# A change to a kernel

A Trainium2 kernel in Tile for eight cores. Each change is traced through the code before it is run; then its result is given, and at the end why.

## The inputs

From the reference program:

~~~python
D_MODEL = 2048
BATCH = 1
SEQ = 1024
DEPTH = 1
MIX_W = D_MODEL
ATT_W = MIX_W // 2
HEAD_DIM = 128
N_ATT_HEADS = ATT_W // HEAD_DIM
CONV_W = MIX_W // 4
CONV_TAPS = 3
POOL_W = MIX_W - ATT_W - CONV_W
POOL_WINDOWS = (2, 4, 8, 16)
POOL_GROUP = POOL_W // len(POOL_WINDOWS)
Q_BLOCK = 128
LN_EPS = 1e-5
DEEPNORM_ALPHA = (2 * DEPTH) ** 0.25
DEEPNORM_BETA = (8 * DEPTH) ** -0.25
IN_WIDTHS = (ATT_W, ATT_W, ATT_W, ATT_W, N_ATT_HEADS,
             CONV_W, CONV_W, CONV_W, CONV_W, POOL_W, POOL_W)
IN_W = sum(IN_WIDTHS)
IN_SPLITS = tuple(sum(IN_WIDTHS[:i + 1]) for i in range(len(IN_WIDTHS) - 1))
kernel_name = "hybrid_fox_shortconv_pool_deepnorm"
_drawn_inputs = setup_float32
def setup_float32(seed: int = 0) -> dict:
    key = jax.random.key(0)
    ks = jax.random.split(key, 10)
    x = jax.random.normal(ks[0], (BATCH, SEQ, D_MODEL), jnp.float32)
    w_in = jax.random.normal(ks[1], (DEPTH, D_MODEL, IN_W), jnp.float32) * D_MODEL ** -0.5
    b_f = jax.random.uniform(ks[2], (DEPTH, N_ATT_HEADS), jnp.float32, 1.0, 4.0)
    conv_w = jax.random.normal(ks[3], (DEPTH, CONV_TAPS, CONV_W), jnp.float32) * CONV_TAPS ** -0.5
    pool_w = jax.random.normal(ks[4], (DEPTH, len(POOL_WINDOWS), POOL_GROUP, POOL_GROUP),
                               jnp.float32) * POOL_GROUP ** -0.5
    pool_scale = 1.0 + 0.1 * jax.random.normal(ks[5], (DEPTH, POOL_W), jnp.float32)
    w_out = jax.random.normal(ks[6], (DEPTH, MIX_W, D_MODEL), jnp.float32) * (
        MIX_W ** -0.5 * DEEPNORM_BETA)
    ln_g = 1.0 + 0.1 * jax.random.normal(ks[7], (DEPTH, D_MODEL), jnp.float32)
    ln_b = 0.02 * jax.random.normal(ks[8], (DEPTH, D_MODEL), jnp.float32)
    return {"x": x, "w_in": w_in, "b_f": b_f, "conv_w": conv_w, "pool_w": pool_w,
            "pool_scale": pool_scale, "w_out": w_out, "ln_g": ln_g, "ln_b": ln_b}
def setup_float32(seed=0):
    import zlib
    import numpy as np
    out = dict(_drawn_inputs(seed))
    spreads = {}
    factors = {'pool_scale': 4.361, 'ln_b': 2.873}
    for name, (base, spread) in spreads.items():
        noise = np.random.default_rng([zlib.crc32(name.encode()), seed]).standard_normal(out[name].shape)
        drawn = base * np.exp(spread * noise) if base else spread * noise
        out[name] = __import__('jax').numpy.asarray(drawn.astype(out[name].dtype))
    for name, factor in factors.items():
        out[name] = (out[name] * factor).astype(out[name].dtype)
    return out
def setup_inputs():
    return {k: jnp.asarray(v).astype(jnp.bfloat16) for k, v in setup_float32(0).items()}
~~~

## The kernel

This version passes the check below.

~~~python
import numpy as np
import ml_dtypes
import concourse.bass as bass
import concourse.tile as tile
from concourse import mybir
from concourse.libnrt import (
    TRN2_NUM_CORES_PER_NODE,
    PhysicalAddress,
    get_dma_mask_from_physical,
    logical_to_physical_core_id,
)
BF = mybir.dt.bfloat16
F32 = mybir.dt.float32
ALU = mybir.AluOpType
ACTF = mybir.ActivationFunctionType
ALPHA = 2.0 ** 0.25
SCALE = 128 ** -0.5
NEG = -1.0e30
def input_shard_spec():
    return {}
def _tables():
    bf = ml_dtypes.bfloat16
    idt = np.arange(128)
    ident = np.eye(128, dtype=np.float32)
    upper = (idt[:, None] <= idt[None, :]).astype(np.float32)
    cb = np.concatenate([ident, upper, np.ones((128, 128), np.float32)], 1).astype(bf)
    mask = np.where(idt[None, :] <= idt[:, None], 0.0, NEG).astype(np.float32)
    group = (idt[:, None] % 32 == idt[None, :] % 32).astype(np.float32) * 0.25
    cf = np.concatenate([mask, group], 1).astype(np.float32)
    band = np.zeros((8, 128, 3, 128), np.float32)
    tp = idt[:, None]
    t = idt[None, :]
    for r in range(8):
        w = (2, 4, 8, 16)[r // 2]
        inw = (tp <= t) & (tp > t - w)
        band[r, :, 0] = inw / np.minimum(t + 1, w) - (tp == t)
        band[r, :, 1] = inw / float(w) - (tp == t)
        band[r, :, 2] = ((tp - 128) > t - w) / float(w)
    return cb, cf, band.reshape(8, 128, 384).astype(bf)
def kernel(tc, ins, outs):
    nc = tc.nc
    x, w_in, w_out = ins["x"], ins["w_in"], ins["w_out"]
    out = outs[0]
    cb_np, cf_np, band_np = _tables()
    cb_d = nc.inline_tensor(cb_np, name="cb_tab")
    cf_d = nc.inline_tensor(cf_np, name="cf_tab")
    band_d = nc.inline_tensor(band_np, name="band_tab")
    nc.scalar.preload_act_table_set("natural_log_exp_and_others")
    ps = nc.sync.partition_id()
    def mm(*a, **k):
        return tc.keep_in_program_order(nc.tensor.matmul(*a, **k))
    def tp(*a, **k):
        return tc.keep_in_program_order(nc.tensor.transpose(*a, **k))
    pa = nc.scalar.partition_id()
    w3 = w_in[0].rearrange("(k p) n -> p k n", p=128)
    with (
        tc.sbuf_pool(name="over", bufs=1) as ovp,
        tc.tile_pool(name="dr", bufs=1, space=bass.MemoryType.DRAM) as drp,
        tc.sbuf_pool(name="const", bufs=1) as cpool,
        tc.sbuf_pool(name="work", bufs=2) as wp,
        tc.psum_pool(name="ps", bufs=1) as pp,
    ):
        yrA = [cpool.tile([128, 8, 32], BF, name=f"yrA{p}") for p in range(4)]
        yrB = [cpool.tile([128, 8, 32], BF, name=f"yrB{p}") for p in range(4)]
        ysA = [cpool.tile([128, 8, 32], BF, name=f"ysA{p}") for p in range(4)]
        ysB = [cpool.tile([128, 8, 32], BF, name=f"ysB{p}") for p in range(4)]
        og = [drp.tile([256, 2048], BF, name=f"og{p}") for p in range(2)]
        ogs = [None, None] + [cpool.tile([128, 8, 512], BF, name=f"ogs{p}") for p in (2, 3)]
        for t in ogs[2:]:
            nc.gpsimd.memset(t[:], 0.0)
        xn = [cpool.tile([128, 16, 256], BF, name=f"xn{p}") for p in range(4)]
        osrc = [cpool.tile([128, 512], BF, name=f"osrc{p}") for p in range(4)]
        xs = [ovp.tile([128, 2048], BF, name=f"xs{b}", offset=b * 4096) for b in range(8)]
        wpu = ovp.tile([128, 16, 128], BF, name="wpu", offset=32768)
        wpuT = ovp.tile([128, 16, 128], BF, name="wpuT", offset=32768 + 4096)
        wo = [ovp.tile([128, 8, 2048], BF, name="wo0", offset=0), ovp.tile([128, 8, 2048], BF, name="wo1", offset=32768)]
        cb = cpool.tile([128, 384], BF, name="cb")
        cf = cpool.tile([128, 256], F32, name="cf")
        wnat = cpool.tile([128, 16, 385], BF, name="wnat")
        wq = cpool.tile([128, 16, 128], BF, name="wq")
        wk = cpool.tile([128, 16, 128], BF, name="wk")
        wc1 = cpool.tile([128, 16, 128], BF, name="wc1")
        wc2 = cpool.tile([128, 16, 128], BF, name="wc2")
        pw = cpool.tile([128, 64], BF, name="pw")
        psc = cpool.tile([128, 64], BF, name="psc")
        bf_t = cpool.tile([128, 1], BF, name="bf_t")
        band = cpool.tile([128, 384], BF, name="band")
        cw = cpool.tile([128, 3], BF, name="cw")
        xres = cpool.tile([128, 4, 512], BF, name="xres")
        gb = cpool.tile([128, 2, 512], BF, name="gb")
        ident, upper, ones = cb[:, 0:128], cb[:, 128:256], cb[:, 256:384]
        maskt, grp = cf[:, 0:128], cf[:, 128:256]
        def ldx(eng, b):
            eng.dma_start(out=xs[b][:], in_=x[0, b * 128:(b + 1) * 128, :])
        warm = ovp.tile([128, 512], BF, name="warm", offset=40960)
        nc.vector.memset(warm[:], 0.0)
        nc.scalar.dma_start(out=cb[:], in_=cb_d[:, :])
        ldx(nc.sync, 0)
        ldx(nc.sync, 1)
        nc.scalar.dma_start(out=wk[:], in_=w3[:, :, bass.ds(pa * 128 + 1024, 128)])
        ldx(nc.sync, 2)
        ldx(nc.sync, 3)
        nc.scalar.dma_start(out=wq[:], in_=w3[:, :, bass.ds(pa * 128, 128)])
        nc.sync.dma_start(out=wc1[:, :, 0:64], in_=w3[:, :, bass.ds(ps * 64 + 4616, 64)])
        nc.sync.dma_start(out=wc1[:, :, 64:128], in_=w3[:, :, bass.ds(ps * 64 + 4104, 64)])
        nc.sync.dma_start(out=wpu[:], in_=w3[:, :, bass.ds((ps // 2) * 128 + 6152, 128)])
        nc.sync.dma_start(out=pw[:], in_=ins["pool_w"][0, bass.ds(ps // 2, 1), :, bass.ds((ps % 2) * 64, 64)].rearrange("g c d -> (g c) d"))
        nc.sync.dma_start(out=psc[:], in_=ins["pool_scale"][0:1, bass.ds(ps * 64, 64)].broadcast_to([128, 64]))
        nc.sync.dma_start(out=wc2[:, :, 0:64], in_=w3[:, :, bass.ds(ps * 64 + 5128, 64)])
        nc.sync.dma_start(out=wc2[:, :, 64:128], in_=w3[:, :, bass.ds(ps * 64 + 5640, 64)])
        nc.sync.dma_start(out=cw[64:128, :], in_=ins["conv_w"][0, :, bass.ds(ps * 64, 64)].rearrange("j c -> c j"))
        nc.sync.dma_start(out=wnat[:, :, 0:128], in_=w3[:, :, bass.ds(ps * 128 + 2048, 128)])
        nc.sync.dma_start(out=wnat[:, :, 192:256], in_=w3[:, :, bass.ds(ps * 64 + 6664, 64)])
        nc.sync.dma_start(out=wnat[:, :, 384:385], in_=w3[:, :, bass.ds(ps + 4096, 1)])
        nc.sync.dma_start(out=wnat[:, :, 256:384], in_=w3[:, :, bass.ds(ps * 128 + 3072, 128)])
        nc.sync.dma_start(out=bf_t[:], in_=ins["b_f"][0:1, bass.ds(ps, 1)].broadcast_to([128, 1]))
        nc.sync.dma_start(out=cf[:], in_=cf_d[:, :])
        nc.sync.dma_start(out=band[:], in_=band_d[bass.ds(ps, 1), :, :].rearrange("r p c -> (r p) c"))
        for b in range(4, 8):
            ldx(nc.sync, b)
        wo_att = w_out[0, 0:1024, :].rearrange("(r p) n -> p r n", p=128)
        wo_cv = w_out[0, 1024:1536, :].rearrange("(r p) n -> p r n", p=64)
        wo_pl = w_out[0, 1536:2048, :].rearrange("(r p) n -> p r n", p=64)
        xv = x[0].rearrange("(p ri) d -> ri p d", p=4)
        qT = cpool.tile([128, 1024], BF, name="qT")
        kT = cpool.tile([128, 1024], BF, name="kT")
        nat = cpool.tile([128, 8, 192], BF, name="nat")
        ncb = cpool.tile([128, 1024], F32, name="ncb")
        uT = cpool.tile([128, 1026], BF, name="uT")
        nc.vector.memset(uT[64:128, 0:2], 0.0)
        epst = cpool.tile([128, 1], F32, name="epst")
        nc.vector.memset(epst[:], 1e-5)
        onet = cpool.tile([128, 1], F32, name="onet")
        nc.vector.memset(onet[:], 1.0)
        cwf = cpool.tile([128, 3], F32, name="cwf")
        bfn = cpool.tile([128, 1], F32, name="bfn")
        with tc.collective(
            replica_groups=[list(range(8))],
            shared_outs=[t[:] for t in yrA + yrB + og + ogs[2:]],
            sems=12,
        ) as cc:
            def tr(b):
                p, hb = b // 2, b % 2
                for h in range(2):
                    pt = pp.tile([128, 8, 128], BF, name=f"xtp{b}_{h}", tag="pp", bufs=3)
                    for k in range(8):
                        tp(pt[:, k, :], xs[b][:, (h * 8 + k) * 128:(h * 8 + k + 1) * 128], ident)
                    dst = xn[p][:, h * 8:(h + 1) * 8, hb * 128:(hb + 1) * 128]
                    if h == 0:
                        nc.vector.tensor_copy(dst, pt[:])
                    else:
                        nc.scalar.copy(dst, pt[:])
            def foldT():
                pws = cpool.tile([128, 64], BF, name="pws")
                nc.vector.tensor_mul(pws[:], pw[:], psc[:])
                for h in range(2):
                    pt = pp.tile([128, 8, 128], BF, name=f"wpt{h}", tag="pp", bufs=3)
                    for k in range(8):
                        tp(pt[:, k, :], wpu[:, h * 8 + k, :], ident)
                    if h == 0:
                        nc.vector.tensor_copy(wpuT[:, 0:8], pt[:])
                    else:
                        nc.scalar.copy(wpuT[:, 8:16], pt[:])
                return pws
            def foldM(pws):
                for h in range(2):
                    pw_ps = pp.tile([128, 8, 64], F32, name=f"pwps{h}", tag="pp", bufs=3)
                    for k in range(8):
                        mm(pw_ps[:, k, :], lhsT=wpuT[:, h * 8 + k, :], rhs=pws[:], start=True, stop=True)
                    if h == 0:
                        nc.vector.tensor_copy(wnat[:, h * 8:(h + 1) * 8, 128:192], pw_ps[:])
                    else:
                        nc.scalar.copy(wnat[:, h * 8:(h + 1) * 8, 128:192], pw_ps[:])
                nc.vector.tensor_copy(bfn[:], bf_t[:])
            def silu(dst, e, g, one):
                nc.scalar.activation(e, g, ACTF.Exp, scale=-1.0)
                nc.scalar.activation(e, e, ACTF.Ln, bias=one)
                nc.scalar.activation(e, e, ACTF.Exp, scale=-1.0)
                nc.vector.tensor_mul(dst, g, e)
            ncds, sgps, uhs, yps = {}, {}, {}, {}
            def nat_mm(b):
                p, hb = b // 2, b % 2
                acc = pp.tile([128, 512], F32, name=f"nat{b}", tag="pp", bufs=3)
                for k in range(16):
                    mm(acc[:, 0:385], lhsT=xn[p][:, k, hb * 128:hb * 128 + 128], rhs=wnat[:, k, :],
                                     start=(k == 0), stop=(k == 15))
                z = wp.tile([128, 1], F32, name="z")
                nc.vector.tensor_add(z[:], acc[:, 384:385], bfn[:])
                za = wp.tile([128, 1], F32, name="za")
                nc.vector.scalar_tensor_tensor(za[:], z[:], -1.0, z[:], ALU.mult, ALU.min)
                nc.scalar.activation(za[:], za[:], ACTF.Exp)
                nc.scalar.activation(za[:], za[:], ACTF.Ln, bias=onet[:])
                eg = wp.tile([128, 192], F32, name="eg")
                sgp = wp.tile([128, 192], BF, name="sgp", bufs=4)
                nc.scalar.copy(nat[:, b, :], acc[:, 0:192])
                silu(sgp[:], eg[:], acc[:, 192:384], onet[:])
                sgps[b] = sgp
                nl = wp.tile([128, 1], F32, name="nl")
                nc.vector.tensor_scalar(nl[:], z[:], -1.0, 0.0, ALU.mult, ALU.max)
                nc.vector.tensor_add(nl[:], nl[:], za[:])
                hi = wp.tile([128, 1], BF, name="hi")
                nc.vector.tensor_copy(hi[:], nl[:])
                hif = wp.tile([128, 1], F32, name="hif")
                nc.vector.tensor_copy(hif[:], hi[:])
                lo = wp.tile([128, 1], F32, name="lo")
                nc.vector.tensor_sub(lo[:], nl[:], hif[:])
                uh = wp.tile([128, 2, 128], BF, name="uh", bufs=3)
                nc.vector.tensor_scalar(uh[:, 0], upper, hif[:], None, ALU.mult)
                nc.vector.tensor_scalar(uh[:, 1], upper, lo[:], None, ALU.mult)
                uhs[b] = uh
            def nat_p0(b):
                uh = uhs[b]
                cps = pp.tile([128, 512], F32, name=f"cps{b}", tag="sm", bufs=2)
                mm(cps[:, 0:128], lhsT=ones, rhs=uh[:, 0], start=True, stop=False)
                mm(cps[:, 0:128], lhsT=ones, rhs=uh[:, 1], start=False, stop=True)
                sl = slice(b * 128, (b + 1) * 128)
                if b == 0:
                    nc.vector.tensor_copy(ncb[:, sl], cps[:, 0:128])
                else:
                    nc.vector.tensor_scalar(ncb[:, sl], cps[:, 0:128], ncb[:, b * 128 - 1:b * 128], None, ALU.add)
                ncd = wp.tile([128, 128], F32, name="ncd", bufs=4)
                nc.vector.tensor_add(ncd[:], ncb[:, sl], maskt)
                ncds[b] = ncd
                zp = pp.tile([128, 512], F32, name=f"zp{b}", tag="sm", bufs=2)
                bd = band[:, 0:128] if b == 0 else band[:, 128:256]
                mm(zp[:, 0:64], lhsT=bd, rhs=nat[:, b, 128:192], start=True, stop=(b == 0))
                if b > 0:
                    mm(zp[:, 0:64], lhsT=band[:, 256:384], rhs=nat[:, b - 1, 128:192], start=False, stop=True)
                yp = wp.tile([128, 64], BF, name="yp", bufs=3)
                nc.vector.tensor_mul(yp[:], zp[:, 0:64], sgps[b][:, 0:64])
                yps[b] = yp
            def nat_p1(b):
                p, hb = b // 2, b % 2
                ypt = pp.tile([128, 1024], BF, name=f"ypt{b}", tag="sm", bufs=2)
                tp(ypt[0:64, 0:128], yps[b][:], ident)
                nc.scalar.copy(ysB[p][0:64, hb * 4:hb * 4 + 4, :], ypt[0:64, 0:128].rearrange("c (s i) -> c s i", s=4))
            def tproj(p, w, name):
                acc = pp.tile([128, 512], F32, name=f"{name}{p}", tag="pp", bufs=3)
                for k in range(16):
                    mm(acc[:, 0:256], lhsT=w[:, k, :], rhs=xn[p][:, k, :], start=(k == 0), stop=(k == 15))
                return acc
            def pk(p):
                acc = tproj(p, wk, "k")
                nc.scalar.copy(kT[:, p * 256:(p + 1) * 256], acc[:, 0:256])
            def pq(p):
                acc = tproj(p, wq, "q")
                nc.scalar.mul(qT[:, p * 256:(p + 1) * 256], acc[:, 0:256], SCALE)
            c1s = {}
            def pc1(p):
                a1 = tproj(p, wc1, "c1")
                c1 = wp.tile([128, 256], F32, name="c1s", bufs=2)
                nc.scalar.copy(c1[:], a1[:, 0:256])
                if p == 0:
                    nc.vector.tensor_copy(cwf[64:128, :], cw[64:128, :])
                c1s[p] = c1
            def pc2(p):
                c1 = c1s[p]
                a2 = tproj(p, wc2, "c2")
                ec = wp.tile([128, 256], F32, name="ec", bufs=1)
                tg = wp.tile([128, 256], F32, name="tg", bufs=1)
                silu(tg[64:128], ec[64:128], a2[64:128, 0:256], onet[64:128])
                o = p * 256
                nc.vector.tensor_mul(uT[64:128, o + 2:o + 258], a2[0:64, 0:256], c1[0:64, :])
                nc.vector.tensor_mul(tg[64:128], tg[64:128], c1[64:128, :])
                yc = wp.tile([128, 256], F32, name="yc", bufs=1)
                nc.vector.tensor_scalar(yc[64:128], uT[64:128, o:o + 256], cwf[64:128, 0:1], None, ALU.mult)
                for j in (1, 2):
                    nc.vector.scalar_tensor_tensor(yc[64:128], uT[64:128, o + j:o + j + 256], cwf[64:128, j:j + 1], yc[64:128],
                                                   ALU.mult, ALU.add)
                nc.vector.tensor_mul(ysB[p][64:128, :, :], yc[64:128].rearrange("c (s i) -> c s i", s=8),
                                     tg[64:128].rearrange("c (s i) -> c s i", s=8))
            prs, rrs, pTs, yas = {}, {}, {}, {}
            def a1(b):
                nk = (b + 1) * 128
                s_ps = pp.tile([128, 1024], F32, name=f"s{b}", tag="s", bufs=1)
                for c0 in range(0, nk, 512):
                    c1 = min(nk, c0 + 512)
                    mm(s_ps[:, c0:c1], lhsT=qT[:, b * 128:(b + 1) * 128], rhs=kT[:, c0:c1], start=True, stop=True)
                s_sb = wp.tile([128, 1024], F32, name="ssb")
                mx = wp.tile([128, 2], F32, name="mx")
                if b > 0:
                    nc.vector.tensor_tensor_reduce(s_sb[:, 0:b * 128], s_ps[:, 0:b * 128], ncb[:, 0:b * 128], 1.0, NEG,
                                                   ALU.add, ALU.max, mx[:, 0:1])
                nc.vector.tensor_tensor_reduce(s_sb[:, b * 128:nk], s_ps[:, b * 128:nk], ncds[b][:], 1.0,
                                               mx[:, 0:1] if b > 0 else NEG, ALU.add, ALU.max, mx[:, 1:2])
                nm = wp.tile([128, 1], F32, name="nm")
                nc.vector.tensor_scalar(nm[:], mx[:, 1:2], -1.0, None, ALU.mult)
                pr = wp.tile([128, 1024], BF, name="pr")
                rs = wp.tile([128, 1], F32, name="rs")
                nc.scalar.activation(pr[:, 0:nk], s_sb[:, 0:nk], ACTF.Exp, bias=nm[:], accum_out=rs[:])
                rr = wp.tile([128, 1], F32, name="rr", bufs=3)
                nc.vector.reciprocal(rr[:], rs[:])
                prs[b], rrs[b] = pr, rr
            def a2(b):
                pr = prs[b]
                pT = wp.tile([128, 8, 128], BF, name="pT")
                t_ps = pp.tile([128, 8, 128], BF, name=f"pt{b}", tag="pt", bufs=1)
                for j in range(b + 1):
                    tp(t_ps[:, j, :], pr[:, j * 128:(j + 1) * 128], ident)
                n0 = (2 * b + 4) // 3
                nc.vector.tensor_copy(pT[:, 0:n0], t_ps[:, 0:n0])
                if n0 <= b:
                    nc.scalar.copy(pT[:, n0:b + 1], t_ps[:, n0:b + 1])
                pTs[b] = pT
            def a3(b):
                pT = pTs[b]
                yv = pp.tile([128, 512], F32, name=f"yv{b}", tag="sm", bufs=2)
                for j in range(b + 1):
                    mm(yv[:, 0:128], lhsT=pT[:, j, :], rhs=nat[:, j, 0:128], start=(j == 0), stop=(j == b))
                ya = wp.tile([128, 128], BF, name="ya")
                nc.vector.scalar_tensor_tensor(ya[:], yv[:, 0:128], rrs[b][:], sgps[b][:, 64:192], ALU.mult, ALU.mult)
                yas[b] = ya
            def a4(b):
                p, hb = b // 2, b % 2
                yat = pp.tile([128, 1024], BF, name=f"yat{b}", tag="sm", bufs=2)
                tp(yat[:, 0:128], yas[b][:], ident)
                nc.scalar.copy(ysA[p][:, hb * 4:hb * 4 + 4, :], yat[:, 0:128].rearrange("c (s i) -> c s i", s=4))
            incs = {}
            def send(dst, src, slot):
                incs[slot] = cc.remote_dma_broadcast_einops(dst[:], src[:], remote_sem=cc.sems[slot], rearrange="R p S c -> S p R c")
            def sB(p):
                send(yrB[p], ysB[p], 4 + p)
            def sA(p):
                send(yrA[p], ysA[p], p)
            accs = {}
            def opm(p, a):
                yr = (yrA, yrB)[a][p]
                slot = a * 4 + p
                cc.wait_inc(cc.sems[slot], incs[slot], acquire=[yr[:]])
                if a == 1:
                    accs[p] = pp.tile([128, 512], F32, name=f"op{p}", tag="pp", bufs=3)
                acc = accs[p]
                for r in range(8):
                    for j in range(4):
                        mm(acc[j * 32:(j + 1) * 32, :], lhsT=yr[:, r, :],
                                         rhs=wo[a][:, r, j * 512:(j + 1) * 512],
                                         start=(a == 1 and r == 0), stop=(a == 0 and r == 7), tile_position=(0, j * 32))
            mvs = {}
            def lna(p):
                acc = accs[p]
                zt = wp.tile([128, 512], F32, name="zt")
                nc.vector.scalar_tensor_tensor(zt[:], xres[:, p, :], ALPHA, acc[:], ALU.mult, ALU.add)
                st = wp.tile([128, 6], F32, name="st")
                nc.vector.bn_stats(st[:], zt[:])
                mv = wp.tile([128, 3], F32, name="mv")
                nc.vector.bn_aggr(mv[:, 0:2], st[:])
                nc.vector.tensor_mul(mv[:, 2:3], mv[:, 0:1], mv[:, 0:1])
                mvs[p] = (zt, mv)
            def lnb(p):
                zt, mv = mvs[p]
                gp = pp.tile([128, 512], F32, name=f"gp{p}", tag="sm", bufs=2)
                mm(gp[:, 0:3], lhsT=grp, rhs=mv[:], start=True, stop=True)
                gs = wp.tile([128, 4], F32, name="gs")
                nc.vector.tensor_copy(gs[:, 0:3], gp[:, 0:3])
                nc.vector.tensor_add(gs[:, 1:2], gs[:, 1:2], gs[:, 2:3])
                nc.vector.tensor_mul(gs[:, 3:4], gs[:, 0:1], gs[:, 0:1])
                nc.vector.tensor_sub(gs[:, 1:2], gs[:, 1:2], gs[:, 3:4])
                rstd = wp.tile([128, 1], F32, name="rstd")
                nc.scalar.activation(rstd[:], gs[:, 1:2], ACTF.Ln, bias=epst[:])
                nc.scalar.activation(rstd[:], rstd[:], ACTF.Exp, scale=-0.5)
                nc.vector.scalar_tensor_tensor(zt[:], zt[:], gs[:, 0:1], gb[:, 0, :], ALU.subtract, ALU.mult)
                nc.vector.scalar_tensor_tensor(osrc[p][:], zt[:], rstd[:], gb[:, 1, :], ALU.mult, ALU.add)
                if p == 0:
                    gather(0)
            def gather(p):
                if p < 2:
                    incs[8 + p] = cc.remote_dma_broadcast_einops(og[p][:], osrc[p][:], remote_sem=cc.sems[8 + p],
                                                         repeat="R (j i) c -> S (R i) (j c)", sizes=dict(j=4))
                    return
                for arm in tc.SwitchCoreId([mybir.EngineType.Pool], n=2 * TRN2_NUM_CORES_PER_NODE):
                    first = arm.logical - arm.logical % 8
                    chip = [logical_to_physical_core_id(first + r, arm.node_id_4, trn_type="TRN2") for r in range(8)]
                    root = PhysicalAddress.from_phys(chip[0])
                    rank = arm.logical % 8
                    cc.remote_dma(ogs[p][:, rank, :], osrc[p][:], remote_sem=cc.sems[8 + p], pid=root.pnc, routing_id=root.rid,
                                  dma_engine_mask=get_dma_mask_from_physical(chip[rank], chip[0]))
                    if rank == 0:
                        n = sum(bin(get_dma_mask_from_physical(c, chip[0])).count("1") for c in chip)
                        cc.wait_inc(cc.sems[8 + p], n, acquire=[ogs[p][:]])
            def store(p):
                dst = og[p][:] if p < 2 else ogs[p][:]
                if p < 2:
                    cc.wait_inc(cc.sems[8 + p], incs[8 + p], acquire=[dst])
                if p < 2:
                    nc.sync.dma_start(out=out[0, p * 256:(p + 1) * 256, :], in_=dst)
                else:
                    for j in range(4):
                        (nc.sync, nc.scalar)[j % 2].dma_start(
                            out=out[0, p * 256:(p + 1) * 256, j * 512:(j + 1) * 512].rearrange("(r i) c -> i r c", i=32),
                            in_=ogs[p][j * 32:(j + 1) * 32])
            def late_loads():
                for j in range(4):
                    nc.sync.dma_start(out=xres[j * 32:(j + 1) * 32], in_=xv[bass.ds(ps * 32, 32), :, j * 512:(j + 1) * 512])
                    nc.sync.dma_start(out=gb[j * 32:(j + 1) * 32, 0, :], in_=ins["ln_g"][0:1, j * 512:(j + 1) * 512].broadcast_to([32, 512]))
                    nc.sync.dma_start(out=gb[j * 32:(j + 1) * 32, 1, :], in_=ins["ln_b"][0:1, j * 512:(j + 1) * 512].broadcast_to([32, 512]))
                for q in range(4):
                    sl = slice(q * 2, q * 2 + 2)
                    nc.sync.dma_start(out=wo[1][0:64, sl], in_=wo_pl[:, sl])
                    nc.sync.dma_start(out=wo[1][64:128, sl], in_=wo_cv[:, sl])
                for q in range(4):
                    sl = slice(q * 2, q * 2 + 2)
                    nc.sync.dma_start(out=wo[0][:, sl], in_=wo_att[:, sl])
            wps = pp.tile([128, 512], F32, name="wps", tag="pp", bufs=3)
            for _ in range(14):
                mm(wps[:], lhsT=warm[:, 0:128], rhs=warm[:], start=True, stop=True)
            tr(0); tr(1); pk(0); tr(2); tr(3); pk(1); pq(0); pq(1)
            pc1(0); pws = foldT(); pc1(1); pc2(0); foldM(pws); pc2(1)
            nat_mm(0); nat_mm(1); nat_p0(0); a1(0); tr(4); nat_mm(2)
            nat_p0(1); nat_p1(0); a1(1); a2(0); tr(5); nat_mm(3)
            nat_p0(2); nat_p1(1); a3(0); a2(1); a1(2)
            late_loads()
            pk(2); a4(0); sB(0); a3(1); nat_p0(3); nat_p1(2); a2(2)
            tr(6); a4(1); sA(0); a1(3); nat_p1(3); sB(1); a3(2)
            tr(7)
            pq(2); a4(2); a2(3)
            nat_mm(4); a3(3)
            nat_mm(5); a4(3); sA(1); nat_p0(4); a1(4)
            pc1(2); nat_p0(5); nat_p1(4); a2(4); a1(5)
            pc2(2); nat_p1(5); a3(4); a2(5); sB(2)
            pk(3); a4(4); a3(5)
            pq(3); a4(5); sA(2)
            opm(0, 1); opm(0, 0); lna(0)
            nat_mm(6); lnb(0); store(0); nat_mm(7); nat_p0(6); a1(6)
            opm(1, 1); nat_p0(7); nat_p1(6); a2(6); a1(7)
            opm(1, 0); nat_p1(7); a3(6); lna(1)
            pc1(3); a2(7); a4(6)
            pc2(3); a3(7); sB(3); lnb(1)
            opm(2, 1); a4(7); sA(3); gather(1); store(1)
            opm(2, 0); lna(2)
            opm(3, 1); lnb(2); opm(3, 0)
            gather(2)
            store(2)
            lna(3); lnb(3)
            gather(3)
            store(3)
~~~

## The check

Each version is built for the chip and then run in the instruction-level simulator with its race detector on. The run must end, and the outputs must be finite and agree with the reference within bounds. A version can fail by a data race, a semaphore race, a deadlock, NaN or inf, wrong values, a read of memory that it has not written, or a refusal by the build. The simulator fills memory that was never written with NaN and refuses most reads of bytes that still belong to an earlier tile. Tile gives a tile its slot at its first write; tiles of one tag take their slots in the order in which the code first writes them, while other ready work may be reordered; a deadlock over slots is found when the kernel is built.

## Change 1, to the kernel above

~~~diff
--- before.py
+++ after.py
@@ -51,11 +51,10 @@
         return tc.keep_in_program_order(nc.tensor.matmul(*a, **k))
     def tp(*a, **k):
         return tc.keep_in_program_order(nc.tensor.transpose(*a, **k))
-    pa = nc.scalar.partition_id()
     w3 = w_in[0].rearrange("(k p) n -> p k n", p=128)
     with (
         tc.sbuf_pool(name="over", bufs=1) as ovp,
-        tc.tile_pool(name="dr", bufs=1, space=bass.MemoryType.DRAM) as drp,
+        tc.sbuf_pool(name="over2", bufs=1) as xp2,
         tc.sbuf_pool(name="const", bufs=1) as cpool,
         tc.sbuf_pool(name="work", bufs=2) as wp,
         tc.psum_pool(name="ps", bufs=1) as pp,
@@ -64,23 +63,22 @@
         yrB = [cpool.tile([128, 8, 32], BF, name=f"yrB{p}") for p in range(4)]
         ysA = [cpool.tile([128, 8, 32], BF, name=f"ysA{p}") for p in range(4)]
         ysB = [cpool.tile([128, 8, 32], BF, name=f"ysB{p}") for p in range(4)]
-        og = [drp.tile([256, 2048], BF, name=f"og{p}") for p in range(2)]
-        ogs = [None, None] + [cpool.tile([128, 8, 512], BF, name=f"ogs{p}") for p in (2, 3)]
-        for t in ogs[2:]:
-            nc.gpsimd.memset(t[:], 0.0)
-        xn = [cpool.tile([128, 16, 256], BF, name=f"xn{p}") for p in range(4)]
+        xn = [xp2.tile([128, 16, 256], BF, name=f"xn{p}", offset=p * 8192) for p in range(2)]
+        xg = cpool.tile([128, 8, 8, 128], BF, name="xg")
+        xsrc = cpool.tile([128, 8, 128], BF, name="xsrc")
         osrc = [cpool.tile([128, 512], BF, name=f"osrc{p}") for p in range(4)]
-        xs = [ovp.tile([128, 2048], BF, name=f"xs{b}", offset=b * 4096) for b in range(8)]
+        xs = [ovp.tile([128, 2048], BF, name=f"xs{b}", offset=b * 4096) for b in range(4)]
+        xs_own = ovp.tile([128, 1024], BF, name="xs_own", offset=16384)
         wpu = ovp.tile([128, 16, 128], BF, name="wpu", offset=32768)
         wpuT = ovp.tile([128, 16, 128], BF, name="wpuT", offset=32768 + 4096)
         wo = [ovp.tile([128, 8, 2048], BF, name="wo0", offset=0), ovp.tile([128, 8, 2048], BF, name="wo1", offset=32768)]
         cb = cpool.tile([128, 384], BF, name="cb")
         cf = cpool.tile([128, 256], F32, name="cf")
         wnat = cpool.tile([128, 16, 385], BF, name="wnat")
-        wq = cpool.tile([128, 16, 128], BF, name="wq")
-        wk = cpool.tile([128, 16, 128], BF, name="wk")
-        wc1 = cpool.tile([128, 16, 128], BF, name="wc1")
-        wc2 = cpool.tile([128, 16, 128], BF, name="wc2")
+        wq = xp2.tile([128, 16, 128], BF, name="wq", offset=20480)
+        wk = xp2.tile([128, 16, 128], BF, name="wk", offset=16384)
+        wc1 = xp2.tile([128, 16, 128], BF, name="wc1", offset=24576)
+        wc2 = xp2.tile([128, 16, 128], BF, name="wc2", offset=28672)
         pw = cpool.tile([128, 64], BF, name="pw")
         psc = cpool.tile([128, 64], BF, name="psc")
         bf_t = cpool.tile([128, 1], BF, name="bf_t")
@@ -97,10 +95,11 @@
         nc.scalar.dma_start(out=cb[:], in_=cb_d[:, :])
         ldx(nc.sync, 0)
         ldx(nc.sync, 1)
-        nc.scalar.dma_start(out=wk[:], in_=w3[:, :, bass.ds(pa * 128 + 1024, 128)])
+        nc.sync.dma_start(out=wk[:], in_=w3[:, :, bass.ds(ps * 128 + 1024, 128)])
         ldx(nc.sync, 2)
         ldx(nc.sync, 3)
-        nc.scalar.dma_start(out=wq[:], in_=w3[:, :, bass.ds(pa * 128, 128)])
+        nc.sync.dma_start(out=xs_own[:], in_=x[0, bass.ds((ps // 2) * 128 + 512, 128), bass.ds((ps % 2) * 1024, 1024)])
+        nc.sync.dma_start(out=wq[:], in_=w3[:, :, bass.ds(ps * 128, 128)])
         nc.sync.dma_start(out=wc1[:, :, 0:64], in_=w3[:, :, bass.ds(ps * 64 + 4616, 64)])
         nc.sync.dma_start(out=wc1[:, :, 64:128], in_=w3[:, :, bass.ds(ps * 64 + 4104, 64)])
         nc.sync.dma_start(out=wpu[:], in_=w3[:, :, bass.ds((ps // 2) * 128 + 6152, 128)])
@@ -116,8 +115,6 @@
         nc.sync.dma_start(out=bf_t[:], in_=ins["b_f"][0:1, bass.ds(ps, 1)].broadcast_to([128, 1]))
         nc.sync.dma_start(out=cf[:], in_=cf_d[:, :])
         nc.sync.dma_start(out=band[:], in_=band_d[bass.ds(ps, 1), :, :].rearrange("r p c -> (r p) c"))
-        for b in range(4, 8):
-            ldx(nc.sync, b)
         wo_att = w_out[0, 0:1024, :].rearrange("(r p) n -> p r n", p=128)
         wo_cv = w_out[0, 1024:1536, :].rearrange("(r p) n -> p r n", p=64)
         wo_pl = w_out[0, 1536:2048, :].rearrange("(r p) n -> p r n", p=64)
@@ -136,9 +133,26 @@
         bfn = cpool.tile([128, 1], F32, name="bfn")
         with tc.collective(
             replica_groups=[list(range(8))],
-            shared_outs=[t[:] for t in yrA + yrB + og + ogs[2:]],
-            sems=12,
+            shared_outs=[t[:] for t in yrA[:3] + yrB[:3]] + [xg[:]],
+            sems=7,
         ) as cc:
+            def xl(b, k):
+                if b < 4:
+                    return xn[b // 2][:, k, (b % 2) * 128:(b % 2) * 128 + 128]
+                return xg[:, 2 * (b - 4) + k // 8, k % 8, :]
+            def xr(p, k):
+                if p < 2:
+                    return xn[p][:, k, :]
+                return xg[:].rearrange("c (p b h) k i -> c p h k b i", p=2, b=2)[:, p - 2, k // 8, k % 8]
+            def trx():
+                pt = pp.tile([128, 8, 128], BF, name="xtown", tag="pp", bufs=3)
+                for k in range(8):
+                    tp(pt[:, k, :], xs_own[:, k * 128:(k + 1) * 128], ident)
+                nc.vector.tensor_copy(xsrc[:, 0:4], pt[:, 0:4])
+                nc.scalar.copy(xsrc[:, 4:8], pt[:, 4:8])
+                inc = cc.remote_dma_broadcast_einops(xg[:].rearrange("c r k i -> c r (k i)"), xsrc[:].rearrange("c k i -> c (k i)"),
+                                                     remote_sem=cc.sems[6], repeat="R p c -> S p R c")
+                cc.wait_inc(cc.sems[6], inc, acquire=[xg[:]])
             def tr(b):
                 p, hb = b // 2, b % 2
                 for h in range(2):
@@ -182,7 +196,7 @@
                 p, hb = b // 2, b % 2
                 acc = pp.tile([128, 512], F32, name=f"nat{b}", tag="pp", bufs=3)
                 for k in range(16):
-                    mm(acc[:, 0:385], lhsT=xn[p][:, k, hb * 128:hb * 128 + 128], rhs=wnat[:, k, :],
+                    mm(acc[:, 0:385], lhsT=xl(b, k), rhs=wnat[:, k, :],
                                      start=(k == 0), stop=(k == 15))
                 z = wp.tile([128, 1], F32, name="z")
                 nc.vector.tensor_add(z[:], acc[:, 384:385], bfn[:])
@@ -237,7 +251,7 @@
             def tproj(p, w, name):
                 acc = pp.tile([128, 512], F32, name=f"{name}{p}", tag="pp", bufs=3)
                 for k in range(16):
-                    mm(acc[:, 0:256], lhsT=w[:, k, :], rhs=xn[p][:, k, :], start=(k == 0), stop=(k == 15))
+                    mm(acc[:, 0:256], lhsT=w[:, k, :], rhs=xr(p, k), start=(k == 0), stop=(k == 15))
                 return acc
             def pk(p):
                 acc = tproj(p, wk, "k")
@@ -315,18 +329,16 @@
                 yat = pp.tile([128, 1024], BF, name=f"yat{b}", tag="sm", bufs=2)
                 tp(yat[:, 0:128], yas[b][:], ident)
                 nc.scalar.copy(ysA[p][:, hb * 4:hb * 4 + 4, :], yat[:, 0:128].rearrange("c (s i) -> c s i", s=4))
-            incs = {}
             def send(dst, src, slot):
-                incs[slot] = cc.remote_dma_broadcast_einops(dst[:], src[:], remote_sem=cc.sems[slot], rearrange="R p S c -> S p R c")
+                inc = cc.remote_dma_broadcast_einops(dst[:], src[:], remote_sem=cc.sems[slot], rearrange="R p S c -> S p R c")
+                cc.wait_inc(cc.sems[slot], inc, acquire=[dst[:]])
             def sB(p):
-                send(yrB[p], ysB[p], 4 + p)
+                send(yrB[p], ysB[p], (p % 3) * 2 + 1)
             def sA(p):
-                send(yrA[p], ysA[p], p)
+                send(yrA[p], ysA[p], (p % 3) * 2)
             accs = {}
             def opm(p, a):
                 yr = (yrA, yrB)[a][p]
-                slot = a * 4 + p
-                cc.wait_inc(cc.sems[slot], incs[slot], acquire=[yr[:]])
                 if a == 1:
                     accs[p] = pp.tile([128, 512], F32, name=f"op{p}", tag="pp", bufs=3)
                 acc = accs[p]
@@ -360,32 +372,21 @@
                 nc.scalar.activation(rstd[:], rstd[:], ACTF.Exp, scale=-0.5)
                 nc.vector.scalar_tensor_tensor(zt[:], zt[:], gs[:, 0:1], gb[:, 0, :], ALU.subtract, ALU.mult)
                 nc.vector.scalar_tensor_tensor(osrc[p][:], zt[:], rstd[:], gb[:, 1, :], ALU.mult, ALU.add)
-                if p == 0:
-                    gather(0)
             def gather(p):
-                if p < 2:
-                    incs[8 + p] = cc.remote_dma_broadcast_einops(og[p][:], osrc[p][:], remote_sem=cc.sems[8 + p],
-                                                         repeat="R (j i) c -> S (R i) (j c)", sizes=dict(j=4))
-                    return
                 for arm in tc.SwitchCoreId([mybir.EngineType.Pool], n=2 * TRN2_NUM_CORES_PER_NODE):
                     first = arm.logical - arm.logical % 8
                     chip = [logical_to_physical_core_id(first + r, arm.node_id_4, trn_type="TRN2") for r in range(8)]
                     root = PhysicalAddress.from_phys(chip[0])
                     rank = arm.logical % 8
-                    cc.remote_dma(ogs[p][:, rank, :], osrc[p][:], remote_sem=cc.sems[8 + p], pid=root.pnc, routing_id=root.rid,
+                    cc.remote_dma(ogs[p][:, rank, :], osrc[p][:], remote_sem=cc.sems[2 + p], pid=root.pnc, routing_id=root.rid,
                                   dma_engine_mask=get_dma_mask_from_physical(chip[rank], chip[0]))
                     if rank == 0:
                         n = sum(bin(get_dma_mask_from_physical(c, chip[0])).count("1") for c in chip)
-                        cc.wait_inc(cc.sems[8 + p], n, acquire=[ogs[p][:]])
+                        cc.wait_inc(cc.sems[2 + p], n, acquire=[ogs[p][:]])
             def store(p):
-                dst = og[p][:] if p < 2 else ogs[p][:]
-                if p < 2:
-                    cc.wait_inc(cc.sems[8 + p], incs[8 + p], acquire=[dst])
-                if p < 2:
-                    nc.sync.dma_start(out=out[0, p * 256:(p + 1) * 256, :], in_=dst)
-                else:
+                with tc.If(ps == 0):
                     for j in range(4):
-                        (nc.sync, nc.scalar)[j % 2].dma_start(
+                        nc.sync.dma_start(
                             out=out[0, p * 256:(p + 1) * 256, j * 512:(j + 1) * 512].rearrange("(r i) c -> i r c", i=32),
                             in_=ogs[p][j * 32:(j + 1) * 32])
             def late_loads():
@@ -403,33 +404,37 @@
             wps = pp.tile([128, 512], F32, name="wps", tag="pp", bufs=3)
             for _ in range(14):
                 mm(wps[:], lhsT=warm[:, 0:128], rhs=warm[:], start=True, stop=True)
-            tr(0); tr(1); pk(0); tr(2); tr(3); pk(1); pq(0); pq(1)
+            tr(0); tr(1); pk(0); tr(2); tr(3); pk(1); trx(); pq(0); pq(1)
             pc1(0); pws = foldT(); pc1(1); pc2(0); foldM(pws); pc2(1)
-            nat_mm(0); nat_mm(1); nat_p0(0); a1(0); tr(4); nat_mm(2)
-            nat_p0(1); nat_p1(0); a1(1); a2(0); tr(5); nat_mm(3)
+            late_loads()
+            pk(2); pq(2)
+            nat_mm(0); nat_mm(1); nat_p0(0); a1(0); nat_mm(2)
+            nat_p0(1); nat_p1(0); a1(1); a2(0); nat_mm(3)
             nat_p0(2); nat_p1(1); a3(0); a2(1); a1(2)
-            late_loads()
-            pk(2); a4(0); sB(0); a3(1); nat_p0(3); nat_p1(2); a2(2)
-            tr(6); a4(1); sA(0); a1(3); nat_p1(3); sB(1); a3(2)
-            tr(7)
-            pq(2); a4(2); a2(3)
+            pc1(2); a4(0); sB(0); a3(1); nat_p0(3); nat_p1(2); a2(2)
+            pc2(2); a4(1); sA(0); a1(3); nat_p1(3); sB(1); a3(2)
+            pk(3); a4(2); a2(3)
             nat_mm(4); a3(3)
             nat_mm(5); a4(3); sA(1); nat_p0(4); a1(4)
-            pc1(2); nat_p0(5); nat_p1(4); a2(4); a1(5)
-            pc2(2); nat_p1(5); a3(4); a2(5); sB(2)
-            pk(3); a4(4); a3(5)
-            pq(3); a4(5); sA(2)
+            pq(3); nat_p0(5); nat_p1(4); a2(4); a1(5)
+            pc1(3); nat_p1(5); a3(4); a2(5); sB(2)
+            pc2(3); a4(4); a3(5)
+            nat_mm(6); a4(5); sA(2)
+        ogs = [xp2.tile([128, 8, 512], BF, name=f"ogs{p}", offset=p * 8192) for p in range(4)]
+        with tc.collective(
+            replica_groups=[list(range(8))],
+            shared_outs=[yrA[3][:], yrB[3][:]] + [t[:] for t in ogs],
+            sems=6,
+        ) as cc:
             opm(0, 1); opm(0, 0); lna(0)
-            nat_mm(6); lnb(0); store(0); nat_mm(7); nat_p0(6); a1(6)
+            nat_mm(7); lnb(0); gather(0); store(0); nat_p0(6); a1(6)
             opm(1, 1); nat_p0(7); nat_p1(6); a2(6); a1(7)
-            opm(1, 0); nat_p1(7); a3(6); lna(1)
-            pc1(3); a2(7); a4(6)
-            pc2(3); a3(7); sB(3); lnb(1)
-            opm(2, 1); a4(7); sA(3); gather(1); store(1)
-            opm(2, 0); lna(2)
+            opm(1, 0); nat_p1(7); sB(3); a3(6); lna(1); a2(7); a4(6)
+            opm(2, 1); lnb(1); a3(7)
+            opm(2, 0); a4(7); sA(3); lna(2)
+            gather(1); store(1)
             opm(3, 1); lnb(2); opm(3, 0)
-            gather(2)
-            store(2)
+            gather(2); store(2)
             lna(3); lnb(3)
             gather(3)
             store(3)
~~~

### Trace

1. The diff, hunk by hunk.
- Head: `pa` and the DRAM pool `drp` go; SBUF pool `xp2` ("over2") comes.
- Tiles: `og`, the old `ogs` and their memsets go. `xn` shrinks to two tiles at `xp2` offsets 0 and 8192. `xg`, `xsrc` and `xs_own` are new. `wk, wq, wc1, wc2` move to `xp2` at 16384, 20480, 24576 and 28672.
- Loads: `wk` and `wq` now go on sync with `ps`; `xs_own` is loaded; `xs[4..7]` are not.
- First collective: seven semaphores, shared outputs `yrA[:3]`, `yrB[:3]`, `xg`; new `xl`, `xr`, `trx`.
- `nat_mm` and `tproj` read through `xl` and `xr`.
- `send` waits at once on slots `(p % 3) * 2` and `+ 1`; `opm` loses its wait.
- `lnb` no longer calls `gather(0)`; all gathers go to the root on `cc.sems[2 + p]`; `store` sits under `tc.If(ps == 0)`.
- Schedule: reordered, with a second collective holding `ogs` at `xp2` offsets `p * 8192` and six semaphores.

2. Names. `pa` had two uses, the `wk` and `wq` loads, and both now use `ps` on `nc.sync`, the engine that owns `ps`. `og` remains nowhere. `incs` remains nowhere: `send` and `trx` hold a local `inc`. The nested functions use `cc` as a variable of `kernel`, so after the second `as cc` they take the new object. Closed.

3. Space. Constants lose two `ogs` (16384), four `xn` (32768) and four weights (16384), in all 65536 bytes per partition. Added are `xp2` at 32768, `xg` at 8·8·128·2 = 16384 and `xsrc` at 2048, in all 51200. Use falls by 14336. The largest `xp2` end is 28672 + 4096 = 32768, equal to the end of `ogs[3]`.

4. Does `xg` hold the right values? Rank r loads rows `(ps // 2) * 128 + 512` and columns `(ps % 2) * 1024`. For r = 0 these are rows 512 to 639, columns 0 to 1023; for r = 3 rows 640 to 767, columns 1024 to 2047; for r = 7 rows 896 to 1023, the right half.
`trx` transposes eight 128-column pieces, so `xsrc[c,k,i]` is row i, column k·128 + c of that part. `repeat="R p c -> S p R c"` puts it at `xg[c, r, k, i]`, with destination view [128, 8, 1024] and source [128, 1024].
`xl(4,0)` gives `xg[:,0,0]`, `xl(5,9)` gives `xg[:,3,1]`, `xl(7,15)` gives `xg[:,7,7]`. All match.

5. `xr` splits r as `(p b h)` with p = b = 2, so h = 2 and r = 4p + 2b + h. For p = 2, k = 9: index 0, h = 1, k = 1, b = 0, 1 gives r = 1 and 3, the right halves of blocks 4 and 5. For p = 3, k = 15: r = 5 and 7, blocks 6 and 7. Order along the free axis is b then i, as in `xn`.
The operand is [128, 2, 128] against `acc[:, 0:256]`. Is that legal? Both have 256 elements per partition, partitions come from dim 0, and later dims are element steps, which is what the Trainium skill's SBUF page asks. The b step is 2·8·128 = 2048 elements, inside the 16-bit step field. Whether the builder compares ranks is not printed; the hardware form is legal.

6. Who writes `xg` before `pk(2)` reads it? `trx` is traced before `pq(0)`, and `cc.wait_inc(cc.sems[6], inc, acquire=[xg[:]])` hands the tile to later readers. `xs_own` is loaded before `tr(0)`. `xsrc` is written in two halves, 0:4 on Vector and 4:8 on Scalar, both from one PSUM tile of 2 KiB, a single bank. Two engines on one bank collide when unsynchronised, but Tile serializes same-bank accesses of two engines within a tensor. Closed.

7. Overlays in `over`. `late_loads()` is now traced after `foldM(pws)` and `pc2(1)`. It writes `wo[1]` over `wpu`, `wpuT` and `warm`, whose last readers are `foldT`, `foldM` and the warm-up. It writes `wo[0]` over `xs[0..3]` and `xs_own` (16384 to 18432), last read by `tr(3)` and `trx`. All these are traced earlier, so the release precedes the load.

8. Overlays in `xp2`. `ogs[0]` and `ogs[1]` cover `xn[0]`, `xn[1]`, last read by `nat_mm(3)` and the p = 1 projections. `ogs[2]` covers `wk`, `wq`, last read by `pk(3)` and `pq(3)`. `ogs[3]` covers `wc1`, `wc2`, last read by `pc1(3)` and `pc2(3)`. Every one stands in the first block. `nat_mm(7)` in the second block reads `xg` and `wnat`, which `ogs` does not cover.
Could a peer write core 0's `ogs` while core 0 still reads its weights? `ogs` is a shared output of a collective entered after those reads. The entry's ready signals are not printed; they are what a second collective gives.

9. Data for sends. `sB(0)` follows `nat_p1(0)`, `nat_p1(1)`, `pc2(0)`; `sA(0)` follows `a4(0)`, `a4(1)`; `sB(2)` follows `pc2(2)`, `nat_p1(4)`, `nat_p1(5)`; `sB(3)` follows `pc2(3)`, `nat_p1(6)`, `nat_p1(7)`; `sA(3)` follows `a4(7)`. Attention has its operands: `pk(2)`, `pq(2)` precede `a1(4)`, and `pk(3)`, `pq(3)` precede `a1(6)`.

10. Semaphore slots. First block: sA uses 0, 2, 4; sB uses 1, 3, 5; `trx` uses 6, seven in all. Second block: `sA(3)` takes 0, `sB(3)` takes 1, gathers take 2 to 5, six in all. No slot is used twice in a collective. Reuse of physical numbers between collectives would rest on the builder's entry and exit, which are not printed.

11. Is there a cycle through the immediate waits? Every core sends a slot before waiting on it, in the same order. The sharp place is `gather(0)`, where rank 0 waits for all eight before `sB(3)`. Peers send `gather(0)` after `lnb(0)`, which needs `yrA[0]` and `yrB[0]` of the first block. `gather(1)` follows `sA(3)` on all cores, and needs `opm(1, ·)`. No cycle.

12. Pool slots in the new order. Tag `pp`, three slots: `op{p}` runs from `opm(p,1)` to `lna(p)`, and at most `nat7` falls between accumulators. `sgp` has four: `nat_mm(4)` needs `a3(0)`, `nat_mm(6)` needs `a3(2)`, `nat_mm(7)` needs `a3(3)`, all earlier. `rr` has three: `a1(3)` needs `a3(0)`, earlier. `pT` has two: `a2(2)` needs `a3(0)`, `a2(3)` needs `a3(1)`, earlier. `uh` has three: `nat_mm(3)` needs `nat_p0(0)`. `zt` has two: `lna(2)` needs `lnb(0)`. `c1s`: `pc1(2)` needs `pc2(0)`. None blocks.

13. The memset of `ogs` is gone. Does anyone read unwritten bytes? On the root each rank fills `ogs[p][:, rank, :]`, ranks 0 to 7, the whole [128, 8, 512], and the wait counts all their engines. Other cores skip `store`, since `tc.If(ps == 0)` is false. Inside it all DMAs are on `nc.sync`, matching `ps`; the Scalar DMAs were dropped for that. The output is written by core 0 alone, four quarters of 256 rows.

14. Weighing. No fault of values, order or space was found. The riskiest new access is the remote write into `ogs` over former weights, closed by `shared_outs=[yrA[3][:], yrB[3][:]] + [t[:] for t in ogs]` after the first block. The residue is builder behaviour: the rank of the `xr` operand and the second entry. The forecast is a pass.

Verdict before the run: it passes the check (chance of passing: 80 in 100).

### Result

The version passed the check.

## Why change 1 passed

A near version read memory that it had not written, or went out of bounds:

~~~text
concourse.bass_interp.WorkerFailure: Worker process crashed during simulation: 2 (exit code 1), 5 (exit code 1), 6 (exit code 1), 8 (exit code 1)
Worker 2 raised RuntimeError: Attempt to read data for sbuf tensor ogs0_1283 (id: 203) accessed memory that's potentially conflicting with
- xn0_128 (line 66, id: 22)
(The other workers' errors are in this exception's `raised`, and on stderr.)
~~~

From that version to this one:

~~~diff
--- before.py
+++ after.py
@@ -385,8 +385,9 @@
                         cc.wait_inc(cc.sems[2 + p], n, acquire=[ogs[p][:]])
             def store(p):
-                for j in range(4):
-                    (nc.sync if p < 3 else (nc.sync, nc.scalar)[j % 2]).dma_start(
-                        out=out[0, p * 256:(p + 1) * 256, j * 512:(j + 1) * 512].rearrange("(r i) c -> i r c", i=32),
-                        in_=ogs[p][j * 32:(j + 1) * 32])
+                with tc.If(ps == 0):
+                    for j in range(4):
+                        nc.sync.dma_start(
+                            out=out[0, p * 256:(p + 1) * 256, j * 512:(j + 1) * 512].rearrange("(r i) c -> i r c", i=32),
+                            in_=ogs[p][j * 32:(j + 1) * 32])
             def late_loads():
                 for j in range(4):
~~~

The weak place is who reads `ogs`. In `gather`, every core sends to `chip[0]` only, and only the arm with `rank == 0` announces the count and acquires `ogs[p]`. On the other seven cores nothing writes `ogs[p]`, and its bytes at `p * 8192` in `xp2` are the former `xn[0]`, `xn[1]` and weights.

The line that keeps this right is `with tc.If(ps == 0):` in `store`. It confines the reads of `ogs[p]` to the core that received the data. On that core the reads follow `cc.wait_inc(cc.sems[2 + p], n, acquire=[ogs[p][:]])`, and ranks 0 to 7 fill all of [128, 8, 512].

The near version stored on every core. Its message says that reading `ogs0` accessed memory conflicting with `xn0`: a core without the gather read bytes that still belonged to the earlier tile. Workers 2, 5, 6 and 8 crashed; only worker 2's pair is printed, so the same cause for the others is likely. The rule comes from the checker: it refuses most reads of bytes that still belong to an earlier tile.

In the kernel before the change every core stored `ogs` too, but `nc.gpsimd.memset(t[:], 0.0)` wrote those tiles, and they had their own space in `cpool`.

The trace in hindsight. The forecast was right. Step 13 decided it: it asked who reads unwritten `ogs` bytes once the memset is gone, and closed it with `tc.If(ps == 0)`. Step 14 nevertheless named the remote write into `ogs` as the riskiest access; the near run failed on the read.

Step 11 is false in "rank 0 waits for all eight before `sB(3)`": `cc.wait_inc` by default executes nothing and holds no engine, so it does not hold rank 0 before `sB(3)`; rank 0's later uses of `ogs[0]` wait. Its finding of no cycle stands.

Steps 8 and 10 left the second collective's entry to unprinted builder code. The pass settles that and the `xr` operand for the simulator.

To carry over. When a gather fills a buffer on one core only and the change removes its memset or lays it over earlier tiles, check that every read of the buffer is confined to the core that receives it.
